# A change to a kernel

A Trainium2 kernel in Tile for eight cores. Each change is traced through the code before it is run; then its result is given, and at the end why.

## The inputs

From the reference program:

~~~python
D_MODEL = 2048
BATCH = 1
SEQ = 256
DEPTH = 1
HEAD_DIM = 128
N_MIX_HEADS = D_MODEL // HEAD_DIM
N_HEADS_A = 4
N_HEADS_B = 6
N_HEADS_C = 6
DILATED_PATTERNS = ((128, 1), (512, 4), (2048, 16))
C_HEADS_PER_PATTERN = N_HEADS_C // len(DILATED_PATTERNS)
OUT_WIDTH = (N_HEADS_A + N_HEADS_B + C_HEADS_PER_PATTERN) * HEAD_DIM
MOBA_BLOCK = 256
MOBA_TOPK = 3
MOBA_Q_CHUNK = 64
SB_Q_BLOCK = 128
ROPE_THETA = 10000.0
MEM_LEN = 256
CROSS_HEADS = 4
CROSS_HEAD_DIM = 128
D_FF = 4 * D_MODEL
RMS_EPS = 1e-6
NEG_INF = -1e30
kernel_name = "hybrid_moba_stickbreak_dilated_block"
_drawn_inputs = setup_float32
def setup_float32(seed: int = 0) -> dict:
    key = jax.random.key(0)
    ks = jax.random.split(key, 17)
    f32 = jnp.float32
    def nrm(k, shape, scale):
        return jax.random.normal(k, shape, f32) * scale
    def gain(k, shape):
        return 1.0 + 0.02 * jax.random.normal(k, shape, f32)
    cw = CROSS_HEADS * CROSS_HEAD_DIM
    return {
        "x": nrm(ks[0], (BATCH, SEQ, D_MODEL), 1.0),
        "mem": nrm(ks[1], (BATCH, MEM_LEN, D_MODEL), 1.0),
        "g_mix": gain(ks[2], (DEPTH, D_MODEL)),
        "w_in": nrm(ks[3], (DEPTH, D_MODEL, 3 * N_MIX_HEADS * HEAD_DIM), D_MODEL ** -0.5),
        "g_out_a": gain(ks[4], (DEPTH, N_HEADS_A * HEAD_DIM)),
        "g_out_b": gain(ks[5], (DEPTH, N_HEADS_B * HEAD_DIM)),
        "g_out_c": gain(ks[6], (DEPTH, C_HEADS_PER_PATTERN * HEAD_DIM)),
        "w_out": nrm(ks[7], (DEPTH, OUT_WIDTH, D_MODEL), OUT_WIDTH ** -0.5),
        "g_cross": gain(ks[8], (DEPTH, D_MODEL)),
        "g_mem": gain(ks[9], (D_MODEL,)),
        "w_cq": nrm(ks[10], (DEPTH, D_MODEL, cw), D_MODEL ** -0.5),
        "w_ckv": nrm(ks[11], (DEPTH, D_MODEL, 2 * cw), D_MODEL ** -0.5),
        "w_co": nrm(ks[12], (DEPTH, cw, D_MODEL), cw ** -0.5),
        "g_mlp": gain(ks[13], (DEPTH, D_MODEL)),
        "w_up": nrm(ks[14], (DEPTH, D_MODEL, D_FF), D_MODEL ** -0.5),
        "w_down": nrm(ks[15], (DEPTH, D_FF, D_MODEL), D_FF ** -0.5),
        "g_final": gain(ks[16], (D_MODEL,)),
    }
def setup_float32(seed=0):
    import zlib
    import numpy as np
    out = dict(_drawn_inputs(seed))
    spreads = {}
    factors = {'g_out_a': 6.711,
     'g_out_b': 5.355,
     'g_out_c': 8.0,
     'g_cross': 8.0,
     'g_mem': 8.0,
     'g_mlp': 10.331,
     'g_final': 8.506}
    for name, (base, spread) in spreads.items():
        noise = np.random.default_rng([zlib.crc32(name.encode()), seed]).standard_normal(out[name].shape)
        drawn = base * np.exp(spread * noise) if base else spread * noise
        out[name] = __import__('jax').numpy.asarray(drawn.astype(out[name].dtype))
    for name, factor in factors.items():
        out[name] = (out[name] * factor).astype(out[name].dtype)
    return out
def setup_inputs():
    return {k: jnp.asarray(v).astype(jnp.bfloat16) for k, v in setup_float32(0).items()}
~~~

## The kernel

This version passes the check below. Parts that the changes do not touch are left out, as marked.

~~~python
import numpy as np
import ml_dtypes
from concourse import mybir
import concourse.bass as bass
BF = mybir.dt.bfloat16
F32 = mybir.dt.float32
HF = mybir.dt.float16
U16 = mybir.dt.uint16
AF = mybir.ActivationFunctionType
ALU = mybir.AluOpType
AX = mybir.AxisListType
G8 = [list(range(8))]
ALLC = ("core_a", "core_b", "hbm")
NEG = -1.0e30
EPS = 1e-6
def input_shard_spec():
    return {
        "w_out": (None, None, ALLC),
        "w_cq": (None, ALLC, None),
        "w_ckv": (None, None, ("core_a", "core_b")),
        "mem": (None, "hbm", None),
        "w_co": (None, None, ALLC),
# ... lines 23 to 28 left out
def _tables():
# ... lines 30 to 33 left out
    trig = np.zeros((8, 128, 512), np.float32)
    flags = np.zeros((8, 128, 4), np.float32)
    tab = np.zeros((8, 128, 1024), np.float32)
    q = np.arange(256)[:, None]
    k = np.arange(256)[None, :]
    d = q - k
    for c in range(8):
        isA, isB, isC = c < 2, 2 <= c < 5, c >= 5
        if isB:
            trig[c, :, 0:256] = 1.0
            ok = d > 0
        else:
            trig[c, :, 0:256] = cos
            trig[c, :, 256:512] = sin
            ok = d >= 0
            if c == 5:
# ... lines 50 to 52 left out
            if c == 7:
                ok = ok & (d % 16 == 0)
        m = np.where(ok, 0.0, NEG).astype(np.float32)
        mt = m.T
        tab[c, :, 0:256] = mt[0:128, :]
        tab[c, :, 256:384] = mt[128:256, 128:256]
        tab[c, :, 384:512] = m[0:128, 0:128]
        tab[c, :, 512:768] = m[128:256, :]
        if isB:
            kk = np.arange(128)
            tab[c, :, 768:896] = -(kk[:, None] >= kk[None, :]).astype(np.float32)
            tab[c, :, 896:1024] = -1.0
        flags[c, :, 0] = float(not isB)
        flags[c, :, 1] = float(isA)
        flags[c, :, 2] = 1.0 - float(isA)
        flags[c, :, 3] = float(isC)
    sel = np.zeros((8, 128, 23), np.float32)
    for c in range(8):
        sel[c, :, 21] = float(c < 4)
        sel[c, :, 22] = float(c >= 4)
        sel[c, :, 20] = (1.0 / 512 if c < 2 else 1.0 / 768) ** 0.5
    for c in range(5):
        for h in range(2):
            sel[c, :, 10 * h + 2 * c + h] = 1.0
    ident = np.eye(128, dtype=np.float32)
    rot = np.zeros((128, 128), np.float32)
    for i in range(64):
        rot[i + 64, i] = -1.0
        rot[i, i + 64] = 1.0
    cst = np.concatenate([ident, rot], 1)
    return trig, np.concatenate([flags, sel], 2), tab, cst
def kernel(tc, ins, outs):
    nc = tc.nc
    V, S, P, T, Q = nc.vector, nc.scalar, nc.gpsimd, nc.tensor, nc.sync
    trig_np, flags_np, tab_np, cst_np = _tables()
    trig_d = nc.inline_tensor(trig_np.astype(np.float16), name="trig_d")
    flags_d = nc.inline_tensor(flags_np, name="flags_d")
    tab_d = nc.inline_tensor(tab_np.astype(ml_dtypes.bfloat16), name="tab_d")
    cst_d = nc.inline_tensor(cst_np.astype(ml_dtypes.bfloat16), name="cst_d")
    ENG = mybir.EngineType
    with tc.sbuf_pool(name="sb", bufs=1) as sb, tc.psum_pool(name="ps", bufs=1) as pp, \
            tc.manual_schedule(engines={ENG.PE, ENG.Activation, ENG.DVE, ENG.Pool, ENG.SP}):
        def st(name, shape, dt=BF, tag=None):
            return sb.tile(shape, dt, name=name, tag=tag or name)
        def acc(name, shape=(128, 512), dt=F32):
            return pp.tile(list(shape), dt, name=name, tag="acc", bufs=6)
        def tps(name, shape, dt=F32):
            return pp.tile(list(shape), dt, name=name, tag="tp", bufs=2)
        def after(load, trigger):
            tc.add_manual_dep(load.ins, trigger.ins.name,
                              mybir.DependencyInfo(mybir.DependencyClass.Sync, mybir.DependencyReason.DATA),
                              reason="load behind an exchange")
        gr = st("gr", [32, 128])
        S.dma_start(out=gr[0:16], in_=ins["g_mix"][0].rearrange("(c p) -> c p", p=128))
        cst = st("cst", [128, 256])
        S.dma_start(out=cst[:], in_=cst_d[:, :])
        S.preload_act_table_set("natural_log_exp_and_others")
        ident, rot = cst[:, 0:128], cst[:, 128:256]
        xs = st("xs", [128, 2, 2048])
        for t in range(2):
            for k in range(2):
                Q.dma_start(out=xs[:, t, k * 1024:(k + 1) * 1024],
                            in_=ins["x"][0, t * 128:(t + 1) * 128, k * 1024:(k + 1) * 1024])
        pid = Q.partition_id()
        w_in = ins["w_in"][0].rearrange("(c p) e -> p c e", p=128)
        wq, wk, wv = st("wq", [128, 16, 256]), st("wk", [128, 16, 256]), st("wv", [128, 16, 256])
        def load_win(w, off, order=(0, 1, 2, 3)):
            for i in order:
                Q.dma_start(out=w[:, 4 * i:4 * i + 4], in_=w_in[:, 4 * i:4 * i + 4, bass.ds(pid * 256 + off, 256)])
        load_win(wk, 2048, (0, 2, 1, 3))
        trig = st("trig", [128, 512], HF)
        Q.dma_start(out=trig[:], in_=trig_d.rearrange("c p f -> (c p) f")[bass.ds(pid * 128, 128), :])
        load_win(wq, 0)
        flags = st("flags", [128, 27], F32)
        Q.dma_start(out=flags[:], in_=flags_d.rearrange("c p f -> (c p) f")[bass.ds(pid * 128, 128), :])
        tab = st("tab", [128, 1024])
        Q.dma_start(out=tab[:], in_=tab_d.rearrange("c p f -> (c p) f")[bass.ds(pid * 128, 128), :])
        ms = st("ms", [128, 1, 2048])
        Q.dma_start(out=ms[:, 0], in_=ins["mem"][0])
        load_win(wv, 4096)
        wo = st("wo", [128, 12, 256])
        w_out = ins["w_out"][0].rearrange("(c p) e -> p c e", p=128)
        w_ckv = ins["w_ckv"][0].rearrange("(c p) e -> p c e", p=128)
        wkv = st("wkv", [128, 16, 256])
        Q.dma_start(out=wo[:, 0:4], in_=w_out[:, 0:4])
        xc = st("xc", [128, 2, 256])
        P.dma_start(out=gr[16:32], in_=ins["g_mem"].rearrange("(c p) -> c p", p=128))
        gr2 = st("gr2", [16, 128])
        P.dma_start(out=gr2[0:4], in_=ins["g_out_a"][0].rearrange("(c p) -> c p", p=128))
        P.dma_start(out=gr2[4:10], in_=ins["g_out_b"][0].rearrange("(c p) -> c p", p=128))
        P.dma_start(out=gr2[10:12], in_=ins["g_out_c"][0].rearrange("(c p) -> c p", p=128))
        P.dma_start(out=gr2[12:14], in_=ins["g_cross"][0].rearrange("(c p) -> c p", p=128))
        P.dma_start(out=gr2[14:16], in_=ins["g_mlp"][0].rearrange("(c p) -> c p", p=128))
        zero = st("zero", [128, 512])
        V.memset(zero[:], 0.0)
        wrm = tps("wrm", [128, 512])
        def warm(n):
            for _ in range(n):
                T.matmul(wrm[:], zero[:, 0:128], zero[:], start=True, stop=True)
        warm(10)
        cc1 = st("cc1", [128, 4], F32)
        V.memset(cc1[:, 0:1], EPS)
        V.memset(cc1[:, 1:2], 1.0)
        V.memset(cc1[:, 2:3], float(-0.5 * np.log(128.0)))
        epsc, onec, lsc = cc1[:, 0:1], cc1[:, 1:2], cc1[:, 2:3]
        ones = st("ones", [128, 128])
        V.memset(ones[:], 1.0)
        identh = st("identh", [128, 128], HF)
        def rstd(out, ss, n, bias=None):
            S.activation(out, ss, AF.Ln, bias=epsc, scale=1.0 / n)
            if bias is None:
                S.activation(out, out, AF.Exp, scale=-0.5)
            else:
                S.activation(out, out, AF.Exp, scale=-0.5, bias=bias)
        PCS = [(0, 0, 128), (0, 128, 128), (1, 0, 128), (1, 128, 96), (1, 224, 32)]
        XS = [4, 0, 0, 0, 0]
# ... lines 169 to 178 left out
        with tc.collective(replica_groups=G8, shared_outs=[e[:] for e in evs], sems=len(evs)) as cc:
            sems = dict(zip([id(e) for e in evs], cc.sems))
            AG = "R p f -> S p R f"
            A2A = "R p S f -> S p R f"
            def xchg(dst, src, **kw):
                sem = sems[id(dst)]
                inc = cc.remote_dma_broadcast_einops(dst[:].bitcast(U16), src[:].bitcast(U16), remote_sem=sem, **kw)
                trig_ = cc.last_trigger
                cc.wait_inc(sem, inc, acquire=[dst[:]])
                return trig_
# ... lines 189 to 192 left out
            junkv = st("junkv", [128, 512])
            def turn_pe(src, t, dg, g):
                tp = acc("tpx", (128, 4, 128))
                for c in range(4):
                    c2 = g * 4 + c
                    T.matmul(tp[:, c], src[:, t, c2 * 128:(c2 + 1) * 128], dg[:], start=(c == 0), stop=True, skip_group_check=True)
                return tp
            def turn_out(tp, dst, gains, t, g, on_act):
                if gains is None:
                    o = dst[:, g * 4:g * 4 + 4, t * 128:(t + 1) * 128]
                    S.activation(o, tp[:], AF.Copy) if on_act else V.tensor_copy(o, tp[:])
                elif on_act:
                    for c in range(4):
                        S.activation(dst[:, g * 4 + c, t * 128:(t + 1) * 128], tp[:, c], AF.Copy, scale=gains[:, g * 4 + c:g * 4 + c + 1])
                else:
                    V.tensor_tensor(dst[:, g * 4:g * 4 + 4, t * 128:(t + 1) * 128], tp[:],
                                    gains[:, g * 4:g * 4 + 4].unsqueeze(2).to_broadcast([128, 4, 128]), ALU.mult)
            def sq_part(src, t, k, ssq):
                o = k * 1024
                S.activation(junk[:, 0:512], src[:, t, o:o + 512], AF.Square, accum_out=ssq[:, 4 * t + 2 * k:4 * t + 2 * k + 1])
                V.scalar_tensor_tensor(junkv[:, 0:512], src[:, t, o + 512:o + 1024], 1.0, src[:, t, o + 512:o + 1024], ALU.mult, ALU.mult,
                                       accum_out=ssq[:, 4 * t + 2 * k + 1:4 * t + 2 * k + 2])
            ssx = st("ssx", [128, 8], F32)
            rx = st("rx", [128, 2], F32)
            hT = st("hT", [128, 16, 256], HF)
            dgx = [st(f"dgx{t}", [128, 128], HF) for t in range(2)]
            sq_part(xs, 0, 0, ssx)
            sq_part(xs, 0, 1, ssx)
            V.tensor_reduce(rx[:, 0:1], ssx[:, 0:4], AX.X, ALU.add)
            rstd(rx[:, 0:1], rx[:, 0:1], 2048.0)
            gp = tps("gp", [128, 32], BF)
            T.transpose(gp[:], gr[:], ident[0:32, 0:32])
            V.tensor_copy(gt[:, 0:32], gp[:])
            warm(3)
            sq_part(xs, 1, 0, ssx)
            V.tensor_scalar(dgx[0][:], ident, rx[:, 0:1], None, ALU.mult)
            tp0 = [turn_pe(xs, 0, dgx[0], g) for g in range(4)]
            warm(3)
            sq_part(xs, 1, 1, ssx)
            V.tensor_reduce(rx[:, 1:2], ssx[:, 4:8], AX.X, ALU.add)
            rstd(rx[:, 1:2], rx[:, 1:2], 2048.0)
            V.tensor_copy(identh[:], ident)
            turn_out(tp0[0], hT, gmix, 0, 0, False)
            turn_out(tp0[1], hT, gmix, 0, 1, True)
            V.tensor_scalar(dgx[1][:], ident, rx[:, 1:2], None, ALU.mult)
            turn_out(tp0[2], hT, gmix, 0, 2, False)
            turn_out(tp0[3], hT, gmix, 0, 3, False)
            tp1 = [turn_pe(xs, 1, dgx[1], g) for g in range(4)]
            for g in range(4):
                turn_out(tp1[g], hT, gmix, 1, g, g in (1, 3))
            kps = {}
            def projk(t, cs):
                if 0 in cs:
                    kps[t] = acc(f"kps{t}", (128, 2, 128))
                for c in cs:
                    for h in range(2):
                        T.matmul(kps[t][:, h], wk[:, c, h * 128:(h + 1) * 128], hT[:, c, t * 128:(t + 1) * 128],
                                 start=(c == 0 and h == 0), stop=(c == 15), skip_group_check=True)
            projk(0, range(16))
            ssm = st("ssm", [128, 4], F32)
            rm = st("rm", [128, 1], F32)
            dgme = st("dgme", [128, 128], HF)
            def rope_mul(pt, nm, a, n, tt=None):
                if tt is None:
                    tt = []
                b = 256 * len(tt)
                tt.append(st(f"t{len(tt)}{nm}", [128, 2, n], HF))
                V.tensor_tensor(tt[-1][:], pt[:], trig[:, b + a:b + a + n].unsqueeze(1).to_broadcast([128, 2, n]), ALU.mult)
                return tt if len(tt) == 2 else rope_mul(pt, nm, a, n, tt)
            def rope_sum(tt, nm, n, scale):
                rp = tps(f"rp{nm}", [128, 2, n])
                T.matmul(rp[:], ident, tt[0][:], start=True, stop=False)
                T.matmul(rp[:], rot, tt[1][:], start=False, stop=True)
                r = st(f"{nm}r", [128, 2, n], HF)
                S.activation(r[:], rp[:], AF.Copy, scale=scale)
                return r
            memT = st("memT", [128, 16, 128], HF, tag="xs")
            qps = {}
            def projq(t, cs):
                if 0 in cs:
                    qps[t] = acc(f"qps{t}", (128, 2, 128))
                for c in cs:
                    for h in range(2):
                        T.matmul(qps[t][:, h], wq[:, c, h * 128:(h + 1) * 128], hT[:, c, t * 128:(t + 1) * 128],
                                 start=(c == 0 and h == 0), stop=(c == 15), skip_group_check=True)
            vps = {}
            vv = st("vv", [128, 2, 2, 128], HF)
            def projv(t, cs):
                if 0 in cs:
                    vps[t] = acc(f"vps{t}", (128, 2, 128))
                for c in cs:
                    T.matmul(vps[t][:], hT[:, c, t * 128:(t + 1) * 128], wv[:, c], start=(c == 0), stop=(c == 15))
            gsel, gown = st("gsel", [128, 2, 10], F32), st("gown", [128, 2], F32)
            def gains():
                gp1 = tps("gp1", [128, 16], BF)
                T.transpose(gp1[:], gr2[:], ident[0:16, 0:16])
                V.tensor_copy(gt[:, 32:48], gp1[:])
                V.tensor_tensor(gsel[:], flags[:, 4:24].rearrange("p (h j) -> p h j", h=2),
                                gout[:, 0:10].unsqueeze(1).to_broadcast([128, 2, 10]), ALU.mult)
                V.tensor_reduce(gown[:], gsel[:], AX.X, ALU.add)
                V.tensor_scalar(gown[:], gown[:], fC, None, ALU.add)
            projq(0, range(16))
            kt = rope_mul(kps[0], "k0", 0, 128)
            kr = [rope_sum(kt, "k0", 128, 1.0), None]
            projk(1, range(0, 6))
            qt0 = rope_mul(qps[0], "q0", 0, 128)
            qr = [rope_sum(qt0, "q0", 128, float(128 ** -0.5)), None]
            sq_part(ms, 0, 0, ssm)
            sq_part(ms, 0, 1, ssm)
            projk(1, range(6, 10))
            NB = [128, 256]
            maskT, maskQ = [tab[:, 0:128], tab[:, 128:384]], [tab[:, 384:512], tab[:, 512:768]]
            negU, negO = tab[:, 768:896], tab[:, 896:1024]
            mnb = [st(f"mnb{t}", [128, 2]) for t in range(2)]
            m4 = [st(f"m4{t}", [128, 2], F32) for t in range(2)]
            zc = [st(f"zc{t}", [128, 2, NB[t]], F32) for t in range(2)]
            sp = [st(f"sp{t}", [128, 2, NB[t]], HF) for t in range(2)]
            pT = [st(f"pT{t}", [128, 2, NB[t]], HF) for t in range(2)]
            dgm = [st(f"dgm{t}", [128, 2, 128]) for t in range(2)]
            cfac = [st(f"cfac{t}", [128, 2], F32) for t in range(2)]
            mmin = [st(f"mmin{t}", [128, 2], F32) for t in range(2)]
# ... lines 314 to 317 left out
            PS = {}
            def att_sT(t):
                n = NB[t]
                sT[t] = acc(f"sT{t}", (128, 2, n))
                T.matmul(sT[t][:], ident, maskT[t].unsqueeze(1).to_broadcast([128, 2, n]), start=True, stop=False, skip_group_check=True)
                for h in range(2):
                    for b in range(t + 1):
                        T.matmul(sT[t][:, h, b * 128:(b + 1) * 128], kr[b][:, h], qr[t][:, h], start=False,
                                 stop=(h == 1 and b == t), skip_group_check=True)
                V.tensor_scalar(zc[t][:], sT[t][:], 40.0, None, ALU.min)
            def att_se(t):
                S.activation(zc[t][:], zc[t][:], AF.Exp)
            def att_sl(t):
                S.activation(zc[t][:], zc[t][:], AF.Ln, bias=onec)
            def att_sq(t):
                n = NB[t]
                sq[t] = acc(f"sq{t}", (128, 2, n))
                T.matmul(sq[t][:], ident, maskQ[t].unsqueeze(1).to_broadcast([128, 2, n]), start=True, stop=False, skip_group_check=True)
                for h in range(2):
                    for b in range(t + 1):
                        T.matmul(sq[t][:, h, b * 128:(b + 1) * 128], qr[t][:, h], kr[b][:, h], start=False, stop=(h == 1 and b == t), skip_group_check=True)
                pay = V.tensor_reduce(mnb[t][:], sq[t][:], AX.X, ALU.max, negate=True)
                P.tensor_scalar(m4[t][:], mnb[t][:], fS, None, ALU.mult)
                xchg(ev0[t], m4[t], repeat=AG)
                P.tensor_tensor(dgm[t][:], ident.unsqueeze(1).to_broadcast([128, 2, 128]), m4[t][:].unsqueeze(2).to_broadcast([128, 2, 128]), ALU.mult)
                return pay
            def att_sp(t):
                V.scalar_tensor_tensor(sp[t][:], sT[t][:], 60000.0, zc[t][:], ALU.min, ALU.max)
            def att_p(t):
                for b in range(t + 1):
                    T.matmul(sT[t][:, :, b * 128:(b + 1) * 128], ones[:], dgm[t][:], start=False, stop=False, skip_group_check=True)
                T.matmul(sT[t][:], negU, sp[t][:], start=False, stop=(t == 0), skip_group_check=True)
                if t:
                    T.matmul(sT[t][:, :, 0:128], negO, sp[t][:, :, 128:256], start=False, stop=True, skip_group_check=True)
                S.activation(pT[t][:], sT[t][:], AF.Exp)
            def att_v(t):
                S.activation(vv[:, t], vps[t][:], AF.Copy)
            def att_o1(t):
                V.tensor_reduce(mmin[t][:], ev0[t][:, 5:8].rearrange("p r h -> p h r"), AX.X, ALU.min)
                V.tensor_tensor(mmin[t][:], mmin[t][:], m4[t][:], ALU.subtract)
                S.activation(cfac[t][:], mmin[t][:], AF.Exp, scale=fC)
            def att_o2(t):
                lp[t] = tps(f"lp{t}", [128, 2])
                for h in range(2):
                    for b in range(t + 1):
                        T.matmul(lp[t][:, h:h + 1], pT[t][:, h, b * 128:(b + 1) * 128], ones[:, 0:1], start=(h == 0 and b == 0), stop=(b == t), skip_group_check=True)
                o = PS["o", t] = acc(f"o{t}", (128, 2, 128))
                for h in range(2):
                    for b in range(t + 1):
                        T.matmul(o[:, h], pT[t][:, h, b * 128:(b + 1) * 128], vv[:, b, h], start=(h == 0 and b == 0), stop=(b == t), skip_group_check=True)
                pes = pe1[t][:, 256:264].bitcast(F32)
                V.tensor_scalar(sc[t][:], lp[t][:], fA, nfA, ALU.mult, ALU.add)
                V.reciprocal(sc[t][:], sc[t][:])
                V.tensor_tensor(sc[t][:], sc[t][:], cfac[t][:], ALU.mult)
                V.tensor_tensor(pes[:, 2:4], lp[t][:], cfac[t][:], ALU.mult)
            def att_o3(t):
                V.tensor_tensor(os_[t][:], PS["o", t][:], sc[t][:].unsqueeze(2).to_broadcast([128, 2, 128]), ALU.mult)
            def att_send(t):
                pes = pe1[t][:, 256:264].bitcast(F32)
                tp = tps("tpo", [128, 2, 128], HF)
                for h in range(2):
                    T.transpose(tp[:, h], os_[t][:, h], identh[:])
                for h in range(2):
                    S.activation(junk[:, 0:128], os_[t][:, h], AF.Square, scale=fN, accum_out=pes[:, h:h + 1])
                pay = V.tensor_tensor(pe1[t][:, 0:256].rearrange("p (h q) -> p h q", h=2), tp[:],
                                      gown[:].unsqueeze(2).to_broadcast([128, 2, 128]), ALU.mult)
                xchg(ev1[t], pe1[t], repeat=AG)
                return pay
            att_sT(0)
            att_se(0)
            att_sl(0)
            t00 = att_sq(0)
            for i in range(3):
                after(Q.dma_start(out=wkv[:, 4 * i:4 * i + 4], in_=w_ckv[:, 4 * i:4 * i + 4]), t00)
            for i in range(1, 3):
                after(Q.dma_start(out=wo[:, 4 * i:4 * i + 4], in_=w_out[:, 4 * i:4 * i + 4]), t00)
            V.tensor_reduce(rm[:], ssm[:], AX.X, ALU.add)
            rstd(rm[:], rm[:], 2048.0)
            gains()
            projk(1, range(10, 16))
            projv(0, range(0, 8))
            att_sp(0)
            V.tensor_scalar(dgme[:], ident, rm[:], None, ALU.mult)
            att_p(0)
            att_o1(0)
            projv(0, range(8, 16))
            att_v(0)
            mtp = [turn_pe(ms, 0, dgme, g) for g in range(2)]
            turn_out(mtp[0], memT, gmem, 0, 0, False)
            att_o2(0)
            att_o3(0)
            mtp += [turn_pe(ms, 0, dgme, g) for g in range(2, 4)]
            turn_out(mtp[2], memT, gmem, 0, 2, True)
            projq(1, range(0, 6))
            t10 = att_send(0)
            turn_out(mtp[3], memT, gmem, 0, 3, True)
            kt = rope_mul(kps[1], "k1", 128, 128)
            projq(1, range(6, 14))
            kr[1] = rope_sum(kt, "k1", 128, 1.0)
            projq(1, range(14, 16))
            turn_out(mtp[1], memT, gmem, 0, 1, False)
            qt1 = rope_mul(qps[1], "q1", 128, 128)
            wcq = st("wcq", [128, 2, 512])
            wco = st("wco", [128, 4, 256])
            wup = st("wup", [128, 16, 1024])
            w_up = ins["w_up"][0].rearrange("(c p) e -> p c e", p=128)
            def load_up(a, b, trigger):
                for c in range(a, b):
                    after(Q.dma_start(out=wup[:, c], in_=w_up[:, c]), trigger)
            def load_cq(trigger):
                after(Q.dma_start(out=wcq[:], in_=ins["w_cq"][0].rearrange("(c p) e -> p c e", p=128)), trigger)
            def load_co(trigger):
                after(Q.dma_start(out=wco[:], in_=ins["w_co"][0].rearrange("(c p) e -> p c e", p=128)), trigger)
            kc, vc, vT = st("kc", [128, 256], HF), st("vc", [128, 256], HF), st("vT", [128, 256], HF)
            pe7 = st("pe7", [128, 8, 128], HF)
            kvt = st("kvt", [128, 256], HF)
            def kvproj(cs):
                if 0 in cs:
                    PS["kv"] = [acc(f"kvp{h}", (128, 128)) for h in range(2)]
                for c in cs:
                    for h in range(2):
                        T.matmul(PS["kv"][h][:], wkv[:, c, h * 128:(h + 1) * 128], memT[:, c], start=(c == 0), stop=(c == 15))
            def kvsend():
                pv = pe7[:].rearrange("p (a l b) t -> p a l b t", a=2, l=2)
                pay = None
                for h in range(2):
                    o, i_ = pv[:, :, h], PS["kv"][h][:].unsqueeze(1).unsqueeze(1).to_broadcast([128, 2, 2, 128])
                    pay = S.activation(o, i_, AF.Copy) if h else V.tensor_copy(o, i_)
                xchg(ev7, pe7, rearrange=A2A)
                return pay
            def kvpick():
                V.tensor_scalar(kvt[:], ev7[:, 0:2].rearrange("p r t -> p (r t)"), fH0, None, ALU.mult)
                V.scalar_tensor_tensor(kc[:], ev7[:, 2:4].rearrange("p r t -> p (r t)"), fH1, kvt[:], ALU.mult, ALU.add)
                P.tensor_scalar(vt2[:, 0], ev7[:, 4:6].rearrange("p r t -> p (r t)"), fH0, None, ALU.mult)
                P.tensor_scalar(vt2[:, 1], ev7[:, 6:8].rearrange("p r t -> p (r t)"), fH1, None, ALU.mult)
                P.tensor_tensor(vT[:], vt2[:, 0], vt2[:, 1], ALU.add)
            vt2 = st("vt2", [128, 2, 256], HF)
            def vturn():
                vp = acc("vtp", (128, 2, 128), HF)
                for j in range(2):
                    T.transpose(vp[:, j], vT[:, j * 128:(j + 1) * 128], identh[:])
                S.activation(vc[:], vp[:].rearrange("p t d -> p (t d)"), AF.Copy)
# ... lines 460 to 470 left out
            def op1(t):
                e = ev1[t]
                es = e[:, :, 256:264].bitcast(F32)
                mt, msq = (st(f"{n}{t}", [128, 2, 128], HF) for n in ("mix", "msq"))
                mf = mt[:].rearrange("p h t -> p (h t)")
                V.tensor_tensor(mf, e[:, 5, 0:256], e[:, 6, 0:256], ALU.add)
                V.tensor_tensor(mf, mf, e[:, 7, 0:256], ALU.add)
                S.activation(msq[:], mt[:], AF.Square, scale=1.0 / 16)
                PS["mg", t], PS["msq", t] = mt, msq
            def op1b(t):
                es = ev1[t][:, :, 256:264].bitcast(F32)
                V.tensor_reduce(Lr[t][:], es[:, 5:8, 2:4].rearrange("p r s -> p s r"), AX.X, ALU.add)
                V.reciprocal(Lr[t][:], Lr[t][:])
                V.tensor_reduce(ss[t][:, 0:1], es[:, 0:2, 0:2], AX.XY, ALU.add)
                V.tensor_reduce(ss[t][:, 1:2], es[:, 2:5, 0:2], AX.XY, ALU.add)
                rstd(ss[t][:, 0:2], ss[t][:, 0:2], 1.0)
            def op2(t, Rs):
                e = ev1[t]
                if 0 in Rs:
                    PS["pAB", t] = [acc(f"pAB{t}{i}", (128, 256)) for i in range(2)]
                pAB = PS["pAB", t]
                for R in Rs:
                    for h in range(2):
                        T.matmul(pAB[int(R > 1)][:], e[:, R, h * 128:(h + 1) * 128], wo[:, 2 * R + h],
                                 start=(R in (0, 2) and h == 0), stop=(h == 1 and R in (1, 4)))
            def op3a(t):
                pC = PS["pC", t] = acc(f"pC{t}", (128, 2, 256))
                for h in range(2):
                    T.matmul(pC[:, h], PS["mg", t][:, h], woc[:, h], start=(h == 0), stop=True, skip_group_check=True)
            def op3b(t):
                csp = PS["cs", t] = tps("cs", [128, 2])
                for h in range(2):
                    T.matmul(csp[:, h:h + 1], PS["msq", t][:, h], ones[:, 0:1], start=(h == 0), stop=True, skip_group_check=True)
            pcs = [st(f"pcs{t}", [128, 256], HF) for t in range(2)]
            def op4(t):
                S.activation(pcs[t][:], PS["pC", t][:, 0], AF.Copy, scale=Lr[t][:, 0:1])
                V.tensor_tensor(tl[t][:], Lr[t][:], PS["cs", t][:], ALU.mult)
                V.scalar_tensor_tensor(tl[t][:], tl[t][:], 1.0, Lr[t][:], ALU.mult, ALU.mult, accum_out=ss[t][:, 2:3])
                rstd(ss[t][:, 2:3], ss[t][:, 2:3], 1.0)
                V.scalar_tensor_tensor(pcs[t][:], PS["pC", t][:, 1], Lr[t][:, 1:2], pcs[t][:], ALU.mult, ALU.add)
            def op5(t):
                for i in range(2):
                    S.activation(p16[t][:, i], PS["pAB", t][i][:], AF.Copy, scale=ss[t][:, i:i + 1])
            def op6(t):
                V.tensor_scalar(p16[t][:, 2], pcs[t][:], ss[t][:, 2:3], None, ALU.mult)
            def x1a(t):
                x1T = PS["x1T", t] = acc(f"x1T{t}", (128, 2, 128))
                for i in (4, 0, 2, 1):
                    for j in range(2):
                        src = xc[:, t, j * 128:(j + 1) * 128] if i == 4 else p16[t][:, i, j * 128:(j + 1) * 128]
                        T.matmul(x1T[:, j], src, ident if i == 4 else identh[:], start=(i == 4 and j == 0), stop=(i == 1), skip_group_check=True)
                V.tensor_tensor(x1g[t][:], x1T[:], gcr.unsqueeze(2).to_broadcast([128, 2, 128]), ALU.mult)
            def x1s(t):
                S.activation(xsq[t][:], PS["x1T", t][:], AF.Square)
            def xsum(t):
                V.tensor_tensor(x2[t][:], xc[:, t], p16[t][:, 0], ALU.add)
                V.tensor_tensor(x2[t][:], x2[t][:], p16[t][:, 1], ALU.add)
                V.tensor_tensor(x2[t][:], x2[t][:], p16[t][:, 2], ALU.add)
            def x1b(t):
                qp = [acc(f"qp{t}{g}", (128, 2, 128)) for g in range(2)]
                for h in range(4):
                    for j in range(2):
                        T.matmul(qp[h // 2][:, h % 2], wcq[:, j, h * 128:(h + 1) * 128], x1g[t][:, j],
                                 start=(h % 2 == 0 and j == 0), stop=(j == 1), skip_group_check=True)
                s1p = tps("s1p", [64, 2])
                for u in range(2):
                    for j in range(2):
                        T.matmul(s1p[:, u:u + 1], xsq[t][:, j, u * 64:(u + 1) * 64], ones[:, 0:1], start=(u == 0 and j == 0), stop=(j == 1), skip_group_check=True)
                V.tensor_copy(pe2[t][:, 0:4, 0:64], qp[0][:].rearrange("p h (u q) -> p (h u) q", u=2))
                S.activation(pe2[t][:, 4:8, 0:64], qp[1][:].rearrange("p h (u q) -> p (h u) q", u=2), AF.Copy)
                pay = V.tensor_copy(pe2[t][0:64, :, 64:66].bitcast(F32).rearrange("p (h u) o -> p h (u o)", h=4),
                              s1p[:].unsqueeze(1).to_broadcast([64, 4, 2]))
                xchg(ev2[t], pe2[t], rearrange=A2A)
                return pay
            def x1c(t):
                V.tensor_tensor(x1m[t][:], PS["x1T", t][:], gml.unsqueeze(2).to_broadcast([128, 2, 128]), ALU.mult)
# ... lines 547 to 569 left out
            def cr2(t):
                ptp = tps("ptp", [128, 2, 64], HF)
                for j in range(2):
                    T.transpose(ptp[:, j], px[t][:, j * 128:(j + 1) * 128], identh[0:64, 0:64])
                PS["ptp", t] = ptp
            def cr3a(t):
                V.tensor_copy(pxT[t][:], PS["ptp", t][:])
# ... lines 577 to 608 left out
            def load_down(a, b, gate=None):
                for k in range(a, b):
# ... lines 611 to 614 left out
                    if gate is not None:
                        after(ld, gate)
                    wdn.append(wdt[i][:, k % 2])
            wdt = {}
            up = {}
            u2 = [st(f"u2{t}", [128, 8, 128]) for t in range(2)]
            def mlp_up(t, cs):
                if 0 in cs:
                    up[t] = [acc(f"up{t}{b}", (128, 4, 128)) for b in range(2)]
                for c in cs:
                    for f in range(8):
                        T.matmul(up[t][f // 4][:, f % 4], wup[:, c, f * 128:(f + 1) * 128], ev4[t][:, c // 2, (c % 2) * 128:(c % 2) * 128 + 128],
                                 start=(c == 0 and f % 4 == 0), stop=(c == 15), skip_group_check=True)
            def mlp_act(t):
                for b in range(2):
                    ur = st(f"ur{b}", [128, 4, 128], F32)
                    S.activation(ur[:], up[t][b][:], AF.Relu)
                    V.tensor_tensor(u2[t][:, 4 * b:4 * b + 4], ur[:], ur[:], ALU.mult)
            woc = st("woc", [128, 2, 256], HF)
            after(Q.dma_start(out=xc[:], in_=ins["x"][0].rearrange("(t p) d -> p t d", p=128)[:, :, bass.ds(pid * 256, 256)]), t10)
            after(Q.dma_start(out=wkv[:, 12:16], in_=w_ckv[:, 12:16]), t10)
            load_cq(t10)
            load_up(0, 5, t10)
            P.tensor_tensor(woc[:], wo[:, 10:12], gout[:, 10:12].unsqueeze(2).to_broadcast([128, 2, 256]), ALU.mult)
            kvproj(range(0, 8))
            op2(0, range(0, 2))
            op1(0)
            op1b(0)
            qr[1] = rope_sum(qt1, "q1", 128, float(128 ** -0.5))
            op2(0, range(2, 3))
            op3a(0)
            op3b(0)
            op4(0)
# ... lines 648 to 650 left out
            att_se(1)
            op6(0)
            t01 = att_sq(1)
            kvproj(range(8, 11))
            x1a(0)
            att_sl(1)
            x1s(0)
            att_sp(1)
            kvproj(range(11, 16))
            t20 = x1b(0)
            t7 = kvsend()
            load_co(t7)
            load_up(5, 10, t7)
            att_o1(1)
            att_p(1)
            projv(1, range(0, 10))
            cr0(0)
            projv(1, range(10, 16))
            kvpick()
            att_v(1)
            cr1(0)
            att_o2(1)
            att_o3(1)
            warm(2)
            vturn()
            cr2(0)
            cr3a(0)
            t11 = att_send(1)
            t30 = cr3(0)
            load_up(10, 12, t30)
            warm(6)
            x1c(0)
            xsum(0)
# ... lines 684 to 777 left out
            def store(t, a, b):
                return Q.dma_start(out=outs[0][0, t * 128:(t + 1) * 128, a * 256:b * 256], in_=ot[t][:, a:b].rearrange("p r e -> p (r e)"))
# ... lines 780 to 794 left out
~~~

## The check

Each version is built for the chip and then run in the instruction-level simulator with its race detector on. The run must end, and the outputs must be finite and agree with the reference within bounds. A version can fail by a data race, a semaphore race, a deadlock, NaN or inf, wrong values, a read of memory that it has not written, or a refusal by the build. The simulator fills memory that was never written with NaN and refuses most reads of bytes that still belong to an earlier tile. Tile gives a tile its slot at its first write; tiles of one tag take their slots in the order in which the code first writes them, while other ready work may be reordered; a deadlock over slots is found when the kernel is built.

## Change 1, to the kernel above

~~~diff
--- before.py
+++ after.py
@@ -54,14 +54,15 @@
                 ok = ok & (d % 16 == 0)
         m = np.where(ok, 0.0, NEG).astype(np.float32)
         mt = m.T
-        tab[c, :, 0:256] = mt[0:128, :]
-        tab[c, :, 256:384] = mt[128:256, 128:256]
-        tab[c, :, 384:512] = m[0:128, 0:128]
-        tab[c, :, 512:768] = m[128:256, :]
+        tab[c, :, 0:128] = mt[0:128, 0:128]
+        tab[c, :, 128:256] = m[0:128, 0:128]
         if isB:
             kk = np.arange(128)
-            tab[c, :, 768:896] = -(kk[:, None] >= kk[None, :]).astype(np.float32)
-            tab[c, :, 896:1024] = -1.0
+            tab[c, :, 256:384] = -(kk[:, None] >= kk[None, :]).astype(np.float32)
+            tab[c, :, 384:512] = -1.0
+        tab[c, :, 512:640] = mt[0:128, 128:256]
+        tab[c, :, 640:768] = mt[128:256, 128:256]
+        tab[c, :, 768:1024] = m[128:256, :]
         flags[c, :, 0] = float(not isB)
         flags[c, :, 1] = float(isA)
         flags[c, :, 2] = 1.0 - float(isA)
@@ -102,47 +103,48 @@
             tc.add_manual_dep(load.ins, trigger.ins.name,
                               mybir.DependencyInfo(mybir.DependencyClass.Sync, mybir.DependencyReason.DATA),
                               reason="load behind an exchange")
-        gr = st("gr", [32, 128])
-        S.dma_start(out=gr[0:16], in_=ins["g_mix"][0].rearrange("(c p) -> c p", p=128))
+        gr = st("gr", [16, 128])
+        S.dma_start(out=gr[:], in_=ins["g_mix"][0].rearrange("(c p) -> c p", p=128))
         cst = st("cst", [128, 256])
-        S.dma_start(out=cst[:], in_=cst_d[:, :])
+        Q.dma_start(out=cst[:], in_=cst_d[:, :])
         S.preload_act_table_set("natural_log_exp_and_others")
         ident, rot = cst[:, 0:128], cst[:, 128:256]
         xs = st("xs", [128, 2, 2048])
-        for t in range(2):
-            for k in range(2):
-                Q.dma_start(out=xs[:, t, k * 1024:(k + 1) * 1024],
-                            in_=ins["x"][0, t * 128:(t + 1) * 128, k * 1024:(k + 1) * 1024])
+        def load_x(t):
+            return [Q.dma_start(out=xs[:, t, k * 1024:(k + 1) * 1024],
+                                in_=ins["x"][0, t * 128:(t + 1) * 128, k * 1024:(k + 1) * 1024]) for k in range(2)]
+        load_x(0)
         pid = Q.partition_id()
         w_in = ins["w_in"][0].rearrange("(c p) e -> p c e", p=128)
         wq, wk, wv = st("wq", [128, 16, 256]), st("wk", [128, 16, 256]), st("wv", [128, 16, 256])
-        def load_win(w, off, order=(0, 1, 2, 3)):
-            for i in order:
+        def load_win(w, off):
+            for i in range(4):
                 Q.dma_start(out=w[:, 4 * i:4 * i + 4], in_=w_in[:, 4 * i:4 * i + 4, bass.ds(pid * 256 + off, 256)])
-        load_win(wk, 2048, (0, 2, 1, 3))
+        load_win(wk, 2048)
         trig = st("trig", [128, 512], HF)
         Q.dma_start(out=trig[:], in_=trig_d.rearrange("c p f -> (c p) f")[bass.ds(pid * 128, 128), :])
         load_win(wq, 0)
         flags = st("flags", [128, 27], F32)
         Q.dma_start(out=flags[:], in_=flags_d.rearrange("c p f -> (c p) f")[bass.ds(pid * 128, 128), :])
         tab = st("tab", [128, 1024])
-        Q.dma_start(out=tab[:], in_=tab_d.rearrange("c p f -> (c p) f")[bass.ds(pid * 128, 128), :])
+        def load_tab(k):
+            return Q.dma_start(out=tab[:, k * 512:(k + 1) * 512],
+                               in_=tab_d.rearrange("c p f -> (c p) f")[bass.ds(pid * 128, 128), k * 512:(k + 1) * 512])
+        load_tab(0)
+        load_win(wv, 4096)
         ms = st("ms", [128, 1, 2048])
-        Q.dma_start(out=ms[:, 0], in_=ins["mem"][0])
-        load_win(wv, 4096)
         wo = st("wo", [128, 12, 256])
         w_out = ins["w_out"][0].rearrange("(c p) e -> p c e", p=128)
         w_ckv = ins["w_ckv"][0].rearrange("(c p) e -> p c e", p=128)
         wkv = st("wkv", [128, 16, 256])
-        Q.dma_start(out=wo[:, 0:4], in_=w_out[:, 0:4])
         xc = st("xc", [128, 2, 256])
-        P.dma_start(out=gr[16:32], in_=ins["g_mem"].rearrange("(c p) -> c p", p=128))
-        gr2 = st("gr2", [16, 128])
+        gr2 = st("gr2", [32, 128])
         P.dma_start(out=gr2[0:4], in_=ins["g_out_a"][0].rearrange("(c p) -> c p", p=128))
         P.dma_start(out=gr2[4:10], in_=ins["g_out_b"][0].rearrange("(c p) -> c p", p=128))
         P.dma_start(out=gr2[10:12], in_=ins["g_out_c"][0].rearrange("(c p) -> c p", p=128))
         P.dma_start(out=gr2[12:14], in_=ins["g_cross"][0].rearrange("(c p) -> c p", p=128))
         P.dma_start(out=gr2[14:16], in_=ins["g_mlp"][0].rearrange("(c p) -> c p", p=128))
+        P.dma_start(out=gr2[16:32], in_=ins["g_mem"].rearrange("(c p) -> c p", p=128))
         zero = st("zero", [128, 512])
         V.memset(zero[:], 0.0)
         wrm = tps("wrm", [128, 512])
@@ -216,30 +218,26 @@
             rx = st("rx", [128, 2], F32)
             hT = st("hT", [128, 16, 256], HF)
             dgx = [st(f"dgx{t}", [128, 128], HF) for t in range(2)]
-            sq_part(xs, 0, 0, ssx)
-            sq_part(xs, 0, 1, ssx)
+            trr = [st(f"trr{t}", [128, 2, 128], F32, tag="trr") for t in range(2)]
+            def xscale(t):
+                V.tensor_scalar(dgx[t][:], ident, rx[:, t:t + 1], None, ALU.mult)
+            def ropescale(t):
+                rb = tps(f"rb{t}", [128, 128])
+                T.matmul(rb[:], ones[:], dgx[t][:], start=True, stop=True)
+                V.tensor_tensor(trr[t][:], trig[:].rearrange("p (s n) -> p s n", s=2)[:, :, t * 128:(t + 1) * 128],
+                                rb[:].unsqueeze(1).to_broadcast([128, 2, 128]), ALU.mult)
+            gp = tps("gp", [128, 16], BF)
+            T.transpose(gp[:], gr[:], ident[0:16, 0:16])
+            V.tensor_copy(gt[:, 0:16], gp[:])
+            for k in range(4):
+                S.activation(junk[:], xs[:, 0, k * 512:(k + 1) * 512], AF.Square, accum_out=ssx[:, k:k + 1])
+            tp0 = [turn_pe(xs, 0, ident, g) for g in range(4)]
+            for g in range(4):
+                turn_out(tp0[g], hT, gmix, 0, g, False)
             V.tensor_reduce(rx[:, 0:1], ssx[:, 0:4], AX.X, ALU.add)
             rstd(rx[:, 0:1], rx[:, 0:1], 2048.0)
-            gp = tps("gp", [128, 32], BF)
-            T.transpose(gp[:], gr[:], ident[0:32, 0:32])
-            V.tensor_copy(gt[:, 0:32], gp[:])
-            warm(3)
-            sq_part(xs, 1, 0, ssx)
-            V.tensor_scalar(dgx[0][:], ident, rx[:, 0:1], None, ALU.mult)
-            tp0 = [turn_pe(xs, 0, dgx[0], g) for g in range(4)]
-            warm(3)
-            sq_part(xs, 1, 1, ssx)
-            V.tensor_reduce(rx[:, 1:2], ssx[:, 4:8], AX.X, ALU.add)
-            rstd(rx[:, 1:2], rx[:, 1:2], 2048.0)
             V.tensor_copy(identh[:], ident)
-            turn_out(tp0[0], hT, gmix, 0, 0, False)
-            turn_out(tp0[1], hT, gmix, 0, 1, True)
-            V.tensor_scalar(dgx[1][:], ident, rx[:, 1:2], None, ALU.mult)
-            turn_out(tp0[2], hT, gmix, 0, 2, False)
-            turn_out(tp0[3], hT, gmix, 0, 3, False)
-            tp1 = [turn_pe(xs, 1, dgx[1], g) for g in range(4)]
-            for g in range(4):
-                turn_out(tp1[g], hT, gmix, 1, g, g in (1, 3))
+            xscale(0)
             kps = {}
             def projk(t, cs):
                 if 0 in cs:
@@ -248,17 +246,18 @@
                     for h in range(2):
                         T.matmul(kps[t][:, h], wk[:, c, h * 128:(h + 1) * 128], hT[:, c, t * 128:(t + 1) * 128],
                                  start=(c == 0 and h == 0), stop=(c == 15), skip_group_check=True)
-            projk(0, range(16))
+            projk(0, range(0, 12))
+            ropescale(0)
+            projk(0, range(12, 16))
             ssm = st("ssm", [128, 4], F32)
             rm = st("rm", [128, 1], F32)
             dgme = st("dgme", [128, 128], HF)
-            def rope_mul(pt, nm, a, n, tt=None):
-                if tt is None:
-                    tt = []
-                b = 256 * len(tt)
-                tt.append(st(f"t{len(tt)}{nm}", [128, 2, n], HF))
-                V.tensor_tensor(tt[-1][:], pt[:], trig[:, b + a:b + a + n].unsqueeze(1).to_broadcast([128, 2, n]), ALU.mult)
-                return tt if len(tt) == 2 else rope_mul(pt, nm, a, n, tt)
+            def rope_mul(pt, nm, t):
+                tt = []
+                for i in range(2):
+                    tt.append(st(f"t{i}{nm}", [128, 2, 128], HF))
+                    V.tensor_tensor(tt[i][:], pt[:], trr[t][:, i].unsqueeze(1).to_broadcast([128, 2, 128]), ALU.mult)
+                return tt
             def rope_sum(tt, nm, n, scale):
                 rp = tps(f"rp{nm}", [128, 2, n])
                 T.matmul(rp[:], ident, tt[0][:], start=True, stop=False)
@@ -284,25 +283,24 @@
                     T.matmul(vps[t][:], hT[:, c, t * 128:(t + 1) * 128], wv[:, c], start=(c == 0), stop=(c == 15))
             gsel, gown = st("gsel", [128, 2, 10], F32), st("gown", [128, 2], F32)
             def gains():
-                gp1 = tps("gp1", [128, 16], BF)
-                T.transpose(gp1[:], gr2[:], ident[0:16, 0:16])
-                V.tensor_copy(gt[:, 32:48], gp1[:])
+                gp1 = tps("gp1", [128, 32], BF)
+                T.transpose(gp1[:], gr2[:], ident[0:32, 0:32])
+                V.tensor_copy(gt[:, 32:48], gp1[:, 0:16])
+                V.tensor_copy(gt[:, 16:32], gp1[:, 16:32])
                 V.tensor_tensor(gsel[:], flags[:, 4:24].rearrange("p (h j) -> p h j", h=2),
                                 gout[:, 0:10].unsqueeze(1).to_broadcast([128, 2, 10]), ALU.mult)
                 V.tensor_reduce(gown[:], gsel[:], AX.X, ALU.add)
                 V.tensor_scalar(gown[:], gown[:], fC, None, ALU.add)
-            projq(0, range(16))
-            kt = rope_mul(kps[0], "k0", 0, 128)
+            kt = rope_mul(kps[0], "k0", 0)
+            projq(0, range(0, 8))
             kr = [rope_sum(kt, "k0", 128, 1.0), None]
-            projk(1, range(0, 6))
-            qt0 = rope_mul(qps[0], "q0", 0, 128)
+            projq(0, range(8, 16))
+            qt0 = rope_mul(qps[0], "q0", 0)
+            warm(4)
             qr = [rope_sum(qt0, "q0", 128, float(128 ** -0.5)), None]
-            sq_part(ms, 0, 0, ssm)
-            sq_part(ms, 0, 1, ssm)
-            projk(1, range(6, 10))
             NB = [128, 256]
-            maskT, maskQ = [tab[:, 0:128], tab[:, 128:384]], [tab[:, 384:512], tab[:, 512:768]]
-            negU, negO = tab[:, 768:896], tab[:, 896:1024]
+            maskT, maskQ = [tab[:, 0:128], tab[:, 512:768]], [tab[:, 128:256], tab[:, 768:1024]]
+            negU, negO = tab[:, 256:384], tab[:, 384:512]
             mnb = [st(f"mnb{t}", [128, 2]) for t in range(2)]
             m4 = [st(f"m4{t}", [128, 2], F32) for t in range(2)]
             zc = [st(f"zc{t}", [128, 2, NB[t]], F32) for t in range(2)]
@@ -337,9 +335,9 @@
                     for b in range(t + 1):
                         T.matmul(sq[t][:, h, b * 128:(b + 1) * 128], qr[t][:, h], kr[b][:, h], start=False, stop=(h == 1 and b == t), skip_group_check=True)
                 pay = V.tensor_reduce(mnb[t][:], sq[t][:], AX.X, ALU.max, negate=True)
-                P.tensor_scalar(m4[t][:], mnb[t][:], fS, None, ALU.mult)
+                V.tensor_scalar(m4[t][:], mnb[t][:], fS, None, ALU.mult)
                 xchg(ev0[t], m4[t], repeat=AG)
-                P.tensor_tensor(dgm[t][:], ident.unsqueeze(1).to_broadcast([128, 2, 128]), m4[t][:].unsqueeze(2).to_broadcast([128, 2, 128]), ALU.mult)
+                V.tensor_tensor(dgm[t][:], ident.unsqueeze(1).to_broadcast([128, 2, 128]), m4[t][:].unsqueeze(2).to_broadcast([128, 2, 128]), ALU.mult)
                 return pay
             def att_sp(t):
                 V.scalar_tensor_tensor(sp[t][:], sT[t][:], 60000.0, zc[t][:], ALU.min, ALU.max)
@@ -351,7 +349,7 @@
                     T.matmul(sT[t][:, :, 0:128], negO, sp[t][:, :, 128:256], start=False, stop=True, skip_group_check=True)
                 S.activation(pT[t][:], sT[t][:], AF.Exp)
             def att_v(t):
-                S.activation(vv[:, t], vps[t][:], AF.Copy)
+                S.activation(vv[:, t], vps[t][:], AF.Copy, scale=rx[:, t:t + 1])
             def att_o1(t):
                 V.tensor_reduce(mmin[t][:], ev0[t][:, 5:8].rearrange("p r h -> p h r"), AX.X, ALU.min)
                 V.tensor_tensor(mmin[t][:], mmin[t][:], m4[t][:], ALU.subtract)
@@ -387,36 +385,41 @@
             att_se(0)
             att_sl(0)
             t00 = att_sq(0)
+            for ld in load_x(1):
+                after(ld, t00)
             for i in range(3):
-                after(Q.dma_start(out=wkv[:, 4 * i:4 * i + 4], in_=w_ckv[:, 4 * i:4 * i + 4]), t00)
-            for i in range(1, 3):
                 after(Q.dma_start(out=wo[:, 4 * i:4 * i + 4], in_=w_out[:, 4 * i:4 * i + 4]), t00)
-            V.tensor_reduce(rm[:], ssm[:], AX.X, ALU.add)
-            rstd(rm[:], rm[:], 2048.0)
             gains()
-            projk(1, range(10, 16))
-            projv(0, range(0, 8))
+            projv(0, range(0, 12))
             att_sp(0)
-            V.tensor_scalar(dgme[:], ident, rm[:], None, ALU.mult)
             att_p(0)
+            projv(0, range(12, 16))
+            att_v(0)
             att_o1(0)
-            projv(0, range(8, 16))
-            att_v(0)
-            mtp = [turn_pe(ms, 0, dgme, g) for g in range(2)]
-            turn_out(mtp[0], memT, gmem, 0, 0, False)
+            tp1 = [turn_pe(xs, 1, ident, g) for g in range(2)]
+            turn_out(tp1[0], hT, gmix, 1, 0, False)
             att_o2(0)
             att_o3(0)
-            mtp += [turn_pe(ms, 0, dgme, g) for g in range(2, 4)]
-            turn_out(mtp[2], memT, gmem, 0, 2, True)
-            projq(1, range(0, 6))
+            sq_part(xs, 1, 0, ssx)
+            tp1 += [turn_pe(xs, 1, ident, g) for g in range(2, 4)]
             t10 = att_send(0)
-            turn_out(mtp[3], memT, gmem, 0, 3, True)
-            kt = rope_mul(kps[1], "k1", 128, 128)
-            projq(1, range(6, 14))
+            turn_out(tp1[1], hT, gmix, 1, 1, False)
+            turn_out(tp1[2], hT, gmix, 1, 2, True)
+            turn_out(tp1[3], hT, gmix, 1, 3, False)
+            after(load_tab(1), t10)
+            for k in range(2):
+                after(Q.dma_start(out=ms[:, 0, k * 1024:(k + 1) * 1024], in_=ins["mem"][0][:, k * 1024:(k + 1) * 1024]), t10)
+            sq_part(xs, 1, 1, ssx)
+            V.tensor_reduce(rx[:, 1:2], ssx[:, 4:8], AX.X, ALU.add)
+            rstd(rx[:, 1:2], rx[:, 1:2], 2048.0)
+            xscale(1)
+            projk(1, range(0, 16))
+            ropescale(1)
+            kt = rope_mul(kps[1], "k1", 1)
+            projq(1, range(0, 8))
             kr[1] = rope_sum(kt, "k1", 128, 1.0)
-            projq(1, range(14, 16))
-            turn_out(mtp[1], memT, gmem, 0, 1, False)
-            qt1 = rope_mul(qps[1], "q1", 128, 128)
+            projq(1, range(8, 16))
+            qt1 = rope_mul(qps[1], "q1", 1)
             wcq = st("wcq", [128, 2, 512])
             wco = st("wco", [128, 4, 256])
             wup = st("wup", [128, 16, 1024])
@@ -632,15 +635,15 @@
                     V.tensor_tensor(u2[t][:, 4 * b:4 * b + 4], ur[:], ur[:], ALU.mult)
             woc = st("woc", [128, 2, 256], HF)
             after(Q.dma_start(out=xc[:], in_=ins["x"][0].rearrange("(t p) d -> p t d", p=128)[:, :, bass.ds(pid * 256, 256)]), t10)
-            after(Q.dma_start(out=wkv[:, 12:16], in_=w_ckv[:, 12:16]), t10)
+            for i in range(4):
+                after(Q.dma_start(out=wkv[:, 4 * i:4 * i + 4], in_=w_ckv[:, 4 * i:4 * i + 4]), t10)
             load_cq(t10)
-            load_up(0, 5, t10)
             P.tensor_tensor(woc[:], wo[:, 10:12], gout[:, 10:12].unsqueeze(2).to_broadcast([128, 2, 256]), ALU.mult)
-            kvproj(range(0, 8))
             op2(0, range(0, 2))
             op1(0)
             op1b(0)
             qr[1] = rope_sum(qt1, "q1", 128, float(128 ** -0.5))
+            sq_part(ms, 0, 0, ssm)
             op2(0, range(2, 3))
             op3a(0)
             op3b(0)
@@ -651,16 +654,22 @@
             att_se(1)
             op6(0)
             t01 = att_sq(1)
-            kvproj(range(8, 11))
+            sq_part(ms, 0, 1, ssm)
+            V.tensor_reduce(rm[:], ssm[:], AX.X, ALU.add)
+            rstd(rm[:], rm[:], 2048.0)
+            V.tensor_scalar(dgme[:], ident, rm[:], None, ALU.mult)
             x1a(0)
             att_sl(1)
             x1s(0)
+            t20 = x1b(0)
+            load_up(0, 3, t20)
             att_sp(1)
-            kvproj(range(11, 16))
-            t20 = x1b(0)
+            for g in range(4):
+                turn_out(turn_pe(ms, 0, dgme, g), memT, gmem, 0, g, g in (1, 3))
+            kvproj(range(0, 16))
             t7 = kvsend()
             load_co(t7)
-            load_up(5, 10, t7)
+            load_up(3, 10, t7)
             att_o1(1)
             att_p(1)
             projv(1, range(0, 10))
~~~

### Trace

**Step 1. The hunks, in order.**
- `_tables`: the columns of `tab` are reordered so that 0:512 serves t=0 and 512:1024 serves t=1.
- Start loads: `gr` shrinks to 16 rows and `cst` moves to queue Q. `xs` is loaded by `load_x(t)`, `tab` in halves. The early loads of `ms` and `wo[:, 0:4]` go. `gr2` grows to 32 rows and takes `g_mem`.
- Norm of x: `turn_pe` now takes `ident`, so `hT` holds x times gain, unscaled. New are `trr0/trr1` (tag "trr"), `rb0/rb1` (tag "tp"), `xscale` and `ropescale`.
- `rope_mul` reads `trr[t]`, `gains()` fills `gt[:, 16:32]` too, and the mask slices take the new columns.
- `att_sq`: `m4` and `dgm` move from P to V. `att_v` gains `scale=rx[:, t:t + 1]`.
- Token half 1, the mem norm, the `wkv` and `wup` loads and `kvproj` move later.

**Step 2. Mask columns.** Before, `maskT[1]` was `tab[:, 128:384]`, holding mt[0:128,128:256] then mt[128:256,128:256]. Now 512:640 and 640:768 hold exactly those two. `maskQ[0]` at 128:256 is m[0:128,0:128], and `maskQ[1]` at 768:1024 is m[128:256,:]. `negU` and `negO` are written at 256:384 and 384:512 and read there. For non-B cores these stay zero from `np.zeros`. All 1024 columns agree.

**Step 3. Is `tab` half 1 loaded before it is read?** `after(load_tab(1), t10)` stands after `att_send(0)`. Its readers are `att_sT(1)`, which needs `qr[1]` and so comes after `rope_sum(qt1, ...)`, and `att_sq(1)`. Both come later in the text and depend on the tile. Half 0 is loaded at the start, before `att_sT(0)` and `att_p(0)`.

**Step 4. Does the row norm still reach q, k and v?** `kps[t]` is [head dim, h, token], so its scale varies along the free axis. `rb = ones.T @ dgx[t]` gives rb[p,j] = rx[j,t] on every partition. `trr[t]` is the cos and sin columns t*128:(t+1)*128 times rb: with s=2 and n=256, cos is 0:256 and sin 256:512, as the old `b = 256 * len(tt)` had it. On B cores cos is 1 and sin 0, so the scale is still applied. The rotation mixes partitions at one token, so a token factor commutes with it. v has tokens on partitions, where `scale=rx[:, t:t + 1]` is right. The three projections are all the printed uses of `hT`.

**Step 5. Statistics.** For t=0, S fills `ssx` columns 0..3 from xs columns 0:512, 512:1024, 1024:1536 and 1536:2048; the reduce reads 0:4. For t=1, `sq_part` writes columns 4,5 (k=0) and 6,7 (k=1); the reduce reads 4:8. For mem, columns 0,1 and 2,3 of `ssm` are written before the reduce. `junk[:]` must be 512 wide. Its declaration is left out; `junk[:, 0:512]` beside `junkv` of [128, 512], also sliced 0:512, fits that width, and no printed line contradicts it.

**Step 6. Gains.** `gp` [128,16] from `gr` fills `gt[:, 0:16]`. `gp1` [128,32] is the transpose of `gr2`, with `ident[0:32, 0:32]`. Rows 0:16 go to columns 32:48 as before, and rows 16:32 (`g_mem`) to 16:32. The first reader of `gmem` is the `turn_out` into `memT`, after `gains()`. All 32 rows of `gr2` are written by six DMAs: 4+6+2+2+2+16.

**Step 7. Operand legality.** `ropescale` on V has one PSUM input, `rb`; `rope_mul` likewise has one, `pt`. The Trainium skill's PSUM page allows a VectorE instruction at most one tensor input from PSUM. `dgm` and `m4` read only SBUF. `ones` (bf16) against `dgx` (fp16) is a mix of operand types already present as `msq` against `ones`; `xs` with `ident` is bf16 on both sides. `rx[:, t:t + 1]` is F32 [128,1], a legal pointer scale.

**Step 8. Tag "xs".** Could `memT` take the slot while `xs` is in use? The last accesses to `xs` are `turn_pe(xs, 1, ident, ...)` and `sq_part(xs, 1, 1, ssx)`, all before `projk(1, ...)`. `memT` is first written by the mem `turn_out`, after `att_sp(1)`. The release precedes the write in the text, so no cycle forms.

**Step 9. Tag "trr", one slot.** `trr0` is last read by `rope_mul(qps[0], "q0", 0)`; `trr1` is first written by `ropescale(1)`, after `projk(1)`. One slot suffices, at 2*128*4 = 1024 bytes of added space.

**Step 10. Tag "tp", two slots.** `wrm` keeps one, since `warm` is called to the end of the printed code. The other passes, in the printed code, through gp, rb0, rpk0, rpq0, gp1, lp0, tpo, rb1, rpk1, rpq1, cs, s1p, lp1, ptp and tpo again. Each has its last reader in the text before the next writer: V copies gp; V multiplies by rb0 before `rope_sum` k0; tpo is read by V in `att_send(0)` before `ropescale(1)`. One slot is enough.

**Step 11. Tag "acc", six slots.** tp0 takes 4 and is freed by four `turn_out`s, all before kps0. At `att_o2(0)`, sT0 and vps0 are done and tp1[1] and o0 live. Later tp1[1..3] give 3, and kps1 and qps1 come after. At `op3a(0)` pAB 2 plus pC are 3, where the old code also held two kvp banks. At `x1b(0)` sT1, x1T0 and two qp make 4. The four mem `tpx` are freed one by one. In `kvproj` sT1, x1T0 and two kvp make 4. Would a fixed rotation block on x1T0, held until `x1c(0)`? Slots come from a free pool; under rotation the old sq1 would have needed kvp0, still live, so that reading also contradicts the passing version. Lines 648 to 650 and `cr0` are left out, but the change adds no holder across them.

**Step 12. Q order against triggers.** t00 needs wk, wq, trig, flags and tab half 0, all queued earlier. Behind t00: xs half 1, wo. Behind t10: tab half 1, ms, xc, wkv, wcq. t10 needs wv, gr2 and ev0, none behind t10. t20 needs xc, wcq and wo, all ahead of `load_up(0, 3, t20)`. t7 needs ms and wkv, ahead of its loads. `wup` chunks 0:3, 3:10 and 10:12 are contiguous. No load waits on a trigger that needs a load behind it.

**Step 13. Exchanges.** The order stays ev0[0], ev1[0], ev0[1], ev2[0], ev7, each with its own semaphore through `sems[id(dst)]`. The writer of `m4` is now V; the send reads the tile `m4`, so the dependency follows the tile. V runs reduce, `m4`, `dgm` in order, with Tile's waits between them.

**Step 14. Weighing.** No fault was found. The riskiest new access is the reuse of the `xs` slot by `memT` with token half 1 now read late; it is closed by `sq_part(xs, 1, 1, ssx)` standing before the mem `turn_out`. The unseen width of `junk` is the remaining doubt. The forecast is that the version will pass.

Verdict before the run: it passes the check (chance of passing: 87 in 100).

### Result

The version passed the check.

## Why change 1 passed

A near version deadlocked:

~~~text
concourse.bass_interp.DeadlockException: Deadlock detected!
Tile qp00_704 (needed by I-706, InstMatmult from kernel.py::536) is waiting for a slot of tag 'acc' of pool 'ps' (bufs=6); all of that tag's slots are held by sT1_640, tpx_684, tpx_689, tpx_694, tpx_699, x1T0_672.
If the tiles on a line above must be live at the same time, raise bufs= for their tag or give some of them another tag.
Core 0, ins I-707, InstMatmult from kernel.py::536 deadlocked waiting for instruction I-706, InstMatmult from kernel.py::536 to start in instruction I-707
[cut]
~~~

From that version to this one:

~~~diff
--- before.py
+++ after.py
@@ -217,5 +217,5 @@
             ssx = st("ssx", [128, 8], F32)
             rx = st("rx", [128, 2], F32)
-            hT = st("hT", [128, 16, 256])
+            hT = st("hT", [128, 16, 256], HF)
             dgx = [st(f"dgx{t}", [128, 128], HF) for t in range(2)]
             trr = [st(f"trr{t}", [128, 2, 128], F32, tag="trr") for t in range(2)]
@@ -662,10 +662,9 @@
             att_sl(1)
             x1s(0)
-            mtp = [turn_pe(ms, 0, dgme, g) for g in range(4)]
             t20 = x1b(0)
             load_up(0, 3, t20)
             att_sp(1)
             for g in range(4):
-                turn_out(mtp[g], memT, gmem, 0, g, g in (1, 3))
+                turn_out(turn_pe(ms, 0, dgme, g), memT, gmem, 0, g, g in (1, 3))
             kvproj(range(0, 16))
             t7 = kvsend()
~~~

The place where this version could most easily have broken is the six slots of tag "acc" around `x1b(0)`. Two tiles stay live across it: `sT1`, still to be read by `att_sp(1)` and extended by `att_p(1)`, and `x1T0`, read again by `x1c(0)`. `x1b` needs two more banks, `qp00` and `qp01`, so four are held. The line `turn_out(turn_pe(ms, 0, dgme, g), memT, gmem, 0, g, g in (1, 3))` stands after `x1b(0)` and evacuates each `tpx` beside its write, so none is held there.

The near version built `mtp = [turn_pe(ms, 0, dgme, g) for g in range(4)]` before `x1b(0)` and evacuated it after. Its message lists exactly `sT1_640`, the four `tpx` tiles and `x1T0_672`: 2 + 4 = 6 of 6. `qp00_704`, needed by I-706, would be a seventh. Every line that frees a slot, the `turn_out` calls, `att_p(1)` and `x1c(0)`, comes later than `x1b(0)`. The copies of `qp` on V and S also precede the `turn_out` calls there; likely that queue order closes the cycle. The other line that differs, `hT` with `HF`, changes only the type of an SBUF tile and takes no slot of "acc".

The deciding limit of six slots comes from the code's `bufs=6` and the message, whose six holders all have a later access in the code.

On a chip. No chip run of this version is shown, and a pass in the simulator leaves that open.

The trace in hindsight. The forecast was right. Step 11 decided it: its count at `x1b(0)`, `sT1`, `x1T0` and two `qp`, gives four of six, and the near run's holder list confirms that no other tile was live there besides the `tpx`. No step that the verdict rests on is false. Step 12 lists `flags` among the needs of t00, but the reduce that `att_sq` returns reads only `sq`, and no printed line before it reads `flags`; the overcount is harmless. Step 14 named the "xs" slot as the riskiest access; the near run broke at "acc", which step 11 had closed. Step 5 guessed the width of `junk`, and step 11 rested on the left-out lines 648 to 650 and `cr0`; the pass settles both doubts for the simulator. The recounts hold: 4+6+2+2+2+16 = 32 rows, and 2*128*4 = 1024 bytes for "trr".

To carry over. When a change moves PSUM tiles past another stage, count the slots of the tag at that stage's first write, including tiles whose last reader comes later. Where `manual_schedule` fixes the queues, check that no line freeing a needed slot stands behind that write, or behind work that waits for it, in its engine's queue.
